# A change to a kernel

A Trainium2 kernel in Tile. Each change is traced through the code before it is run; then its result is given, and at the end why.

## The inputs

From the reference program:

~~~python
D_MODEL = 1024
BATCH = 1
SEQ = 512
DEPTH = 2
D_MIX = D_MODEL
CONV_DIM = D_MIX // 2
CONV_GROUPS = 8
CONV_WIDTH = 31
GLA_HEADS = 4
GLA_VAL_DIM = D_MIX // 2
GLA_HEAD_V = GLA_VAL_DIM // GLA_HEADS
GLA_KEY_DIM = GLA_VAL_DIM // 2
GLA_HEAD_K = GLA_KEY_DIM // GLA_HEADS
GATE_RANK = 16
GATE_TAU = 16.0
GLA_CHUNK = 64
IN_COLS = 2 * CONV_DIM + 2 * GLA_KEY_DIM + 2 * GLA_VAL_DIM + GATE_RANK
MEM_LEN = 256
X_HEADS = 4
X_HEAD_DIM = D_MODEL // X_HEADS
D_FF = int(math.ceil(8 * D_MODEL / 3 / 256) * 256)
DEEPNORM_ALPHA = (2 * DEPTH) ** 0.25
DEEPNORM_BETA = (8 * DEPTH) ** -0.25
LN_EPS = 1e-5
kernel_name = "hybrid_conv_gla_deepnorm_trunk"
_drawn_inputs = setup_inputs
def setup_inputs(seed: int = 0) -> dict:
    key = jax.random.key(seed)
    ks = jax.random.split(key, 24)
    nrm = lambda k, shape, scale: jax.random.normal(k, shape, jnp.float32) * scale
    gain = lambda k, shape: 1.0 + nrm(k, shape, 0.02)
    L = DEPTH
    return {
        "x": nrm(ks[0], (BATCH, SEQ, D_MODEL), 1.0),
        "mem": nrm(ks[1], (BATCH, MEM_LEN, D_MODEL), 1.0),
        "ln0_g": gain(ks[2], (D_MODEL,)),
        "ln0_b": nrm(ks[3], (D_MODEL,), 0.02),
        "w_in": nrm(ks[4], (L, D_MODEL, IN_COLS), D_MODEL ** -0.5),
        "w_a2": nrm(ks[5], (L, GATE_RANK, GLA_KEY_DIM), GATE_RANK ** -0.5),
        "b_a": nrm(ks[6], (L, GLA_KEY_DIM), 0.01),
        "conv_w": nrm(ks[7], (L, CONV_WIDTH, CONV_DIM), CONV_WIDTH ** -0.5),
        "conv_b": nrm(ks[8], (L, CONV_DIM), 0.02),
        "conv_ln_g": gain(ks[9], (L, CONV_DIM)),
        "conv_ln_b": nrm(ks[10], (L, CONV_DIM), 0.02),
        "gla_norm_g": gain(ks[11], (L, GLA_HEAD_V)),
        "w_mix_out": nrm(ks[12], (L, D_MIX, D_MODEL), DEEPNORM_BETA * D_MIX ** -0.5),
        "ln1_g": gain(ks[13], (L, D_MODEL)),
        "ln1_b": nrm(ks[14], (L, D_MODEL), 0.02),
        "w_xq": nrm(ks[15], (L, D_MODEL, D_MODEL), D_MODEL ** -0.5),
        "w_xkv": jnp.concatenate([
            nrm(ks[16], (L, D_MODEL, D_MODEL), D_MODEL ** -0.5),
            nrm(jax.random.fold_in(ks[16], 1), (L, D_MODEL, D_MODEL), DEEPNORM_BETA * D_MODEL ** -0.5)], axis=-1),
        "w_xo": nrm(ks[17], (L, D_MODEL, D_MODEL), DEEPNORM_BETA * D_MODEL ** -0.5),
        "ln2_g": gain(ks[18], (L, D_MODEL)),
        "ln2_b": nrm(ks[19], (L, D_MODEL), 0.02),
        "w_ffn_in": nrm(ks[20], (L, D_MODEL, 2 * D_FF), D_MODEL ** -0.5),
        "w_ffn_out": nrm(ks[21], (L, D_FF, D_MODEL), DEEPNORM_BETA * D_FF ** -0.5),
        "ln3_g": gain(ks[22], (L, D_MODEL)),
        "ln3_b": nrm(ks[23], (L, D_MODEL), 0.02),
    }
def setup_inputs(seed=0):
    import zlib
    import numpy as np
    out = dict(_drawn_inputs(seed))
    spreads = {}
    factors = {'b_a': 8.0, 'conv_b': 6.678, 'conv_ln_g': 24.45, 'conv_ln_b': 24.628, 'gla_norm_g': 21.96}
    for name, (base, spread) in spreads.items():
        noise = np.random.default_rng([zlib.crc32(name.encode()), seed]).standard_normal(out[name].shape)
        drawn = base * np.exp(spread * noise) if base else spread * noise
        out[name] = __import__('jax').numpy.asarray(drawn.astype(out[name].dtype))
    for name, factor in factors.items():
        out[name] = (out[name] * factor).astype(out[name].dtype)
    return out
~~~

## The kernel

This version passes the check below. Parts that the changes do not touch are left out, as marked.

~~~python
from contextlib import ExitStack
import numpy as np
import concourse.bacc as _bacc
import concourse.bass as bass
import concourse.tile as _tile
from concourse import mybir
from concourse._compat import with_exitstack
from concourse.bass_utils import run_bass_kernel_spmd
from concourse.masks import make_identity
F32 = mybir.dt.float32
F32R = mybir.dt.float32r
I32 = mybir.dt.int32
U8 = mybir.dt.uint8
AF = mybir.ActivationFunctionType
ALU = mybir.AluOpType
AX = mybir.AxisListType
P = 128
T = 512
D = 1024
L = 2
NT = T // P
NK = D // P
CD = 512
CW = 31
DFF = 2816
MEM = 256
CH = 64
RANK = 16
NCH = T // CH
XH = 4
ALPHA = (2 * L) ** 0.25
EPS = 1e-5
TAU = 16.0
QSCALE = 0.125
XSCALE = 1.0 / 16.0
RING = 4
NBLK = 15
RAW = 4
TMP = 4
EVB = 6
HP = 1500
NR = CW + 5
VS = (256.0 / 3.0) ** 2
BANKS = {"acc": 4, "tr": 2, "cv": 2}
@with_exitstack
def trunk(ctx: ExitStack, tc, a, out):
    nc = tc.nc
    PE, ACT, DVE, POOL = nc.tensor, nc.scalar, nc.vector, nc.gpsimd
    const = ctx.enter_context(tc.tile_pool(name="const", bufs=1))
    lay = ctx.enter_context(tc.tile_pool(name="lay", bufs=1))
    small = ctx.enter_context(tc.tile_pool(name="small", bufs=4))
    tmp = ctx.enter_context(tc.tile_pool(name="tmp", bufs=TMP))
    evp = ctx.enter_context(tc.tile_pool(name="evp", bufs=EVB))
    stage = ctx.enter_context(tc.tile_pool(name="stage", bufs=RAW))
    quad = ctx.enter_context(tc.tile_pool(name="quad", bufs=4))
    ring = ctx.enter_context(tc.tile_pool(name="ring", bufs=RING))
    blk = ctx.enter_context(tc.tile_pool(name="blk", bufs=NBLK))
    psum = ctx.enter_context(tc.tile_pool(name="psum", bufs=2, space=bass.MemoryType.PSUM))
    def f(ap):
        return ap.bitcast(F32)
    def bank(name, tag="acc"):
        return psum.tile([P, 512], F32, tag=tag, name=name, bufs=BANKS[tag])
    def block(shape, dt, name):
        return blk.tile(shape, dt, tag="b", name=name)
    def quarter(shape, name):
        return quad.tile(shape, F32, tag="s", name=name)
    ident = const.tile([P, P], F32, name="ident")
    make_identity(nc, ident)
    causal = const.tile([P, CH], U8, name="causal")
    causal_f = const.tile([P, CH], F32, name="causal_f")
    POOL.memset(causal_f, 1.0)
    for i in range(2):
        POOL.affine_select(
            out=causal_f[i * CH:(i + 1) * CH], in_=causal_f[i * CH:(i + 1) * CH], pattern=[[1, CH]], base=0,
            channel_multiplier=-1, compare_op=ALU.is_ge, fill=0.0,
        )
    DVE.tensor_copy(causal, causal_f)
    reset = const.tile([P, T], F32, name="reset")
    DVE.memset(reset, 1.0)
    DVE.memset(reset[:, 0::CH], 0.0)
    junk = const.tile([P, P], F32, name="junk")
    h = [const.tile([P, D], F32, name=f"h{i}") for i in range(NT)]
    def split(hi, lo, src, eng=DVE):
        ACT.activation(hi, src, AF.Copy)
        eng.tensor_sub(lo, src, f(hi))
    wlo = [[POOL, DVE], 0]
    def wlo_engines(*engs):
        wlo[0], wlo[1] = engs, 0
    def wlo_next():
        e = wlo[0][wlo[1] % len(wlo[0])]
        wlo[1] += 1
        return e
    def new_hT(name):
        return [[block([P, 4, T], F32R, f"hT{j}{i}_{name}") for i in range(2)] for j in range(2)]
    def mov_hT(hT):
        return lambda kt: (hT[0][kt // 4][:, kt % 4, :], hT[1][kt // 4][:, kt % 4, :])
    def wchunk(src, nk, ncol, name, resident=False):
        raw = stage.tile([P, 1024], F32, tag="raw", name=f"raw_{name}")
        rv = raw.rearrange("p (k c) -> p k c", k=nk)
        nc.sync.dma_start(rv, src.rearrange("(k p) c -> p k c", p=P))
        if resident:
            w = block([P, 2, 1024], F32R, f"w_{name}")
        else:
            w = ring.tile([P, 2, 1024], F32R, tag="w", name=f"w_{name}")
        split(w[:, 0, :], w[:, 1, :], raw, wlo_next())
        return (
            w[:, 0, :].rearrange("p (k c) -> p k c", k=nk),
            w[:, 1, :].rearrange("p (k c) -> p k c", k=nk),
        )
    def mm3(o, lh, ll, rh, rl, start, stop):
        PE.matmul(o, lh, rh, start=start, stop=False)
        PE.matmul(o, lh, rl, start=False, stop=False)
        PE.matmul(o, ll, rh, start=False, stop=stop)
    def rstd_of(v, n, name):
        y = small.tile([P, n], F32, tag=f"ny{n}", name=f"y_{name}")
        t = small.tile([P, n], F32, tag=f"nt{n}", name=f"t_{name}")
        s = small.tile([P, n], F32, tag=f"ns{n}", name=f"s_{name}")
        DVE.tensor_scalar(y.bitcast(I32), v.bitcast(I32), -0.5, 1597463007.0 - 2.0 ** 31, ALU.mult, ALU.add)
        def vyy():
            if n > 1:
                DVE.tensor_mul(t, y, v)
                DVE.tensor_mul(t, t, y)
            else:
                DVE.scalar_tensor_tensor(t, y, v, y, ALU.mult, ALU.mult)
# ... lines 125 to 130 left out
    def bcast_row(dst, src_row, n, q):
        q.dma_start(dst, src_row.unsqueeze(0).to_broadcast([P, n]))
    def load_gb(g, b, name, q=nc.sync):
        gb = block([P, 2, D], F32, f"gb_{name}")
        bcast_row(gb[:, 0, :], g, D, q)
        bcast_row(gb[:, 1, :], b, D, q)
        return gb
    def ln_stats(tt, name, n=2):
        return small.tile([P, n, 6], F32, tag=f"st{n}", name=f"st_{name}{tt}")
    def layer_norm(tt, st, gb, name, hT=None, store=None):
        ht = h[tt]
        mv = small.tile([P, 2], F32, tag="mv", name=f"mv_{name}{tt}")
        DVE.bn_aggr(mv, st)
        v = small.tile([P, 1], F32, tag="v", name=f"v_{name}{tt}")
        DVE.tensor_scalar(v, mv[:, 1:2], EPS, VS, ALU.add, ALU.mult)
        tail = store is not None and tt == NT - 1
        for i in range(2):
            s = slice(i * 512, (i + 1) * 512)
            DVE.scalar_tensor_tensor(
                ht[:, s], ht[:, s], mv[:, 0:1], gb[:, 0, s], ALU.subtract, ALU.mult)
        y = rstd_of(v, 1, f"{name}{tt}")
        for i in range(2):
            for c0 in range(i * 512, (i + 1) * 512, 256 if tail else 512):
                s = slice(c0, c0 + (256 if tail else 512))
                DVE.scalar_tensor_tensor(ht[:, s], ht[:, s], y, gb[:, 1, s], ALU.mult, ALU.add)
                if store is not None:
                    (nc.scalar if c0 % 512 else nc.sync).dma_start(store[:, s], ht[:, s])
            if hT is None:
                continue
            pt = bank(f"lt_{name}{tt}_{i}", tag="tr")
            for k in range(4):
                c = (i * 4 + k) * P
                PE.transpose(pt[:, k * P:(k + 1) * P], ht[:, c:c + P], ident)
            pv = pt.rearrange("p (k t) -> p k t", k=4)
            if callable(hT):
                hT(i, tt, pv)
                continue
            ts_ = slice(tt * P, (tt + 1) * P)
            split(hT[0][i][:, :, ts_], hT[1][i][:, :, ts_], pv)
    def proj_feat(w, mov, specs, name, n=T, halves=False):
        work = []
        for si, (c0, ncol, evac) in enumerate(specs):
# ... lines 173 to 176 left out
            work.append((kk, wcs, banks, evac))
        parts = [(0, n // 2), (n // 2, n)] if halves else [(0, n)]
        for t0, t1 in parts:
            for kk, wcs, banks, evac in work:
                for ci, (wh, wl) in enumerate(wcs):
                    for m, bk in enumerate(banks):
                        ms = slice(m * P, (m + 1) * P)
                        for k in range(kk):
                            kt = ci * kk + k
                            mh, ml = mov(kt)
                            mm3(bk[:, t0:t1], wh[:, k, ms], wl[:, k, ms], mh[:, t0:t1],
                                ml[:, t0:t1], kt == 0, kt == NK - 1)
                if t1 == n:
                    with tc.high_priority(offset=HP):
                        for m, bk in enumerate(banks):
                            evac(m, bk[:, :n])
    def proj_tok(w, mov, c0, evac, name, groups=((0, 1), (2, 3))):
        wcs = [wchunk(w[ci * 2 * P:(ci + 1) * 2 * P, c0:c0 + 512], 2, 512, f"{name}{ci}") for ci in range(4)]
        for grp in groups:
            banks = {tt: bank(f"pt_{name}_{tt}") for tt in grp}
            for ci, (wh, wl) in enumerate(wcs):
                for tt in grp:
                    tsl = slice(tt * P, (tt + 1) * P)
                    for k in range(2):
                        kt = ci * 2 + k
                        mh, ml = mov(kt)
                        mm3(banks[tt], mh[:, tsl], ml[:, tsl], wh[:, k, :], wl[:, k, :],
                            kt == 0, kt == NK - 1)
            with tc.high_priority(offset=HP):
                for tt in grp:
                    evac(tt, banks[tt])
            yield
    def run(gen):
        for _ in gen:
            pass
    def out_proj(w, stat, name, scale, norm=None, fin=False):
        nk = len(stat)
        wcs = [wchunk(w[k * P:(k + 1) * P, :], 1, D, f"{name}{k}", resident=k >= RING) for k in range(nk)]
        for tt in range(NT):
            tsl = slice(tt * P, (tt + 1) * P)
            last = tt == NT - 1
            cols = ((0, 512), (512, 768), (768, D)) if last and fin else ((0, 512), (512, D))
            bks = [bank(f"po_{name}_{tt}_{c}") for c in range(len(cols))]
            order = [(k, c) for c in range(len(cols)) for k in range(nk)] if last else \
                [(k, c) for k in range(nk) for c in range(len(cols))]
            for k, c in order:
                wh, wl = wcs[k]
                cs = slice(*cols[c])
                mm3(bks[c][:, :cols[c][1] - cols[c][0]], stat[k][0][:, tsl], stat[k][1][:, tsl],
                    wh[:, 0, cs], wl[:, 0, cs], k == 0, k == nk - 1)
            sw = 256 if last and fin else 512
            st = ln_stats(tt, name, D // sw) if norm is not None else None
            for c, (c0, c1) in enumerate(cols):
                DVE.scalar_tensor_tensor(h[tt][:, c0:c1], h[tt][:, c0:c1], scale, bks[c][:, :c1 - c0],
                                         ALU.mult, ALU.add)
                if norm is not None:
                    for x0 in range(c0, c1, sw):
                        DVE.bn_stats(st[:, x0 // sw, :], h[tt][:, x0:x0 + sw])
            if norm is not None:
                norm(tt, st)
    def add_into(dst, src):
        POOL.dma_start(dst, src, accum_op=ALU.add)
    class Quads:
        def __init__(self, name):
            self.name = name
            self.b = {(i, t): block([P, 2, 4, 256], F32R, f"B{i}{t}_{name}") for t in range(2) for i in range(2)}
            self.raw = {n: quarter([P, 4, 256], f"q{n}_{name}") for n in ("11", "21", "12")}
            self.d = {n: block([P, 2, 4, 256], F32R, f"{n}_{name}") for n in ("T3", "T1", "T2", "T4")}
            self.late = []
        def split_t(self, n, src, s, neg=False):
            hi, lo = self.d[n][:, 0, :, s], self.d[n][:, 1, :, s]
            if neg:
                ACT.activation(hi, src, AF.Copy, scale=-1.0)
                DVE.scalar_tensor_tensor(lo, src, -1.0, f(hi), ALU.mult, ALU.subtract)
            else:
                split(hi, lo, src)
        def take(self, i, tt, pv):
            s = slice((tt % 2) * P, (tt % 2 + 1) * P)
            b = self.b[i, tt // 2]
            r11, r21, r12 = (self.raw[n][:, :, s] for n in ("11", "21", "12"))
            split(b[:, 0, :, s], b[:, 1, :, s], pv)
            if tt < 2:
                ACT.activation((r11, r21)[i], pv, AF.Copy)
            elif i == 0:
                ACT.activation(r12, pv, AF.Copy)
                DVE.tensor_sub(r11, r11, pv)
                self.split_t("T1", r11, s)
            else:
                DVE.tensor_add(r11, r11, pv)
                DVE.tensor_sub(r12, pv, r12)
                def rest():
                    DVE.tensor_sub(r21, r11, r21)
                    self.split_t("T3", r12, s)
                    self.split_t("T2", r11, s, neg=True)
                    self.split_t("T4", r21, s)
                self.late.append(rest)
        def combine(self):
            for rest in self.late:
                rest()
            self.t = [self.d[n] for n in ("T3", "T1", "T2", "T4")]
    def load_quarter(w, kh, c0, name, raw=None):
        if raw is None:
            raw = stage.tile([P, 1024], F32, tag="raw", name=f"raw_{name}")
        nc.sync.dma_start(raw.rearrange("p (k c) -> p k c", k=4),
                          w[kh * 512:(kh + 1) * 512, c0:c0 + 256].rearrange("(k p) c -> p k c", p=P))
        return raw
    def split_quarter(raw, name):
        w = ring.tile([P, 2, 4, 256], F32R, tag="w", name=f"w_{name}")
        flat = w.rearrange("p j k c -> p j (k c)")
        split(flat[:, 0], flat[:, 1], raw)
        return w
    def swiglu_plain(w, q, j, ph, pl, name):
        ws = [[split_quarter(load_quarter(w, kh, c0, f"g{c0}{kh}_{name}"), f"g{c0}{kh}_{name}") for kh in range(2)]
              for c0 in (j * P, DFF + j * P)]
        banks = [[bank(f"pp_f{j}{g}{m}_{name}") for m in range(2)] for g in range(2)]
        for t in range(2):
            for g in range(2):
                for kh in range(2):
                    for m in range(2):
                        ms = slice(m * P, (m + 1) * P)
                        for k in range(4):
                            mm3(banks[g][m][:, t * 256:(t + 1) * 256], ws[g][kh][:, 0, k, ms], ws[g][kh][:, 1, k, ms],
                                q.b[kh, t][:, 0, k, :], q.b[kh, t][:, 1, k, :],
                                kh == 0 and k == 0, kh == 1 and k == 3)
        out = []
        with tc.high_priority(offset=HP):
            for m in range(2):
                sg = tmp.tile([P, T], F32, tag="t", name=f"sg{j}{m}_{name}")
                ACT.activation(sg, banks[0][m], AF.Silu)
                DVE.tensor_mul(sg, sg, banks[1][m])
                split(ph[:, m, :], pl[:, m, :], sg)
                out.append((ph[:, m, :], pl[:, m, :]))
        return out
    def swiglu_seven(w, q, j, ph, pl, i0, name):
        n = lambda s: f"{s}{j}_{name}"
        cg, cu = j * P, DFF + j * P
        s1, s2, s3 = (quarter([P, 1024], n(f"s{i}")) for i in range(1, 4))
        r11 = load_quarter(w, 0, cg, n("a11"))
        load_quarter(w, 0, cu, n("s1"), s1)
        r22 = load_quarter(w, 1, cu, n("a22"))
        r12 = load_quarter(w, 1, cg, n("a12"))
        w1 = split_quarter(r11, n("a11"))
        DVE.tensor_add(s3, s1, r11)
        add_into(s1, r22)
        DVE.tensor_add(s2, s1, r11)
        w7 = split_quarter(s3, n("s3"))
        w6 = split_quarter(s2, n("s2"))
        add_into(s2, r12)
        w2 = split_quarter(r12, n("a12"))
        w5 = split_quarter(s1, n("s1"))
        w3 = split_quarter(s2, n("s4"))
        w4 = split_quarter(r22, n("a22"))
        t3, t1, t2, t4 = q.t
        def product(wq, b, banks, start, stop):
            for m in range(2):
                ms = slice(m * P, (m + 1) * P)
                for k in range(4):
                    wh, wl, bh, bl = wq[:, 0, k, ms], wq[:, 1, k, ms], b[:, 0, k, :], b[:, 1, k, :]
                    o = banks[m][:, :256]
                    PE.matmul(o, wh, bh, start=start and k == 0, stop=False, skip_group_check=True)
                    PE.matmul(o, wh, bl, start=False, stop=False, skip_group_check=True)
                    PE.matmul(o, wl, bh, start=False, stop=stop and k == 3, skip_group_check=True)
        def banks_of(s, tag):
            return [bank(n(f"{s}{m}"), tag=tag) for m in range(2)]
        def two(pool, cols, tag, s):
            return [pool.tile([P, cols], F32, tag=tag, name=n(f"{s}{m}")) for m in range(2)]
        def copies(s):
            x = two(evp, 256, "e", s)
            for m in range(2):
                ACT.activation(x[m], X[m][:, lo], AF.Copy)
            return x
        lo, hi = slice(0, 256), slice(256, 512)
        X = banks_of("fx", "acc")
        product(w1, q.b[0, 0], X, True, False)
        with tc.high_priority(offset=HP):
            x = copies("x")
        W = banks_of("fw", "cv")
        product(w7, t3, W, True, False)
        product(w6, t2, X, False, False)
        with tc.high_priority(offset=HP):
            u2 = copies("u2")
        Y = banks_of("fy", "tr")
        product(w2, q.b[1, 0], Y, True, True)
        with tc.high_priority(offset=HP):
            sg = two(tmp, T, "t", "sg")
            for m in range(2):
                DVE.tensor_add(sg[m][:, lo], Y[m][:, lo], x[m])
                ACT.activation(sg[m][:, lo], sg[m][:, lo], AF.Silu)
        product(w5, t1, X, False, False)
        with tc.high_priority(offset=HP):
            u4 = copies("u4")
            uu = two(tmp, T, "t", "uu")
            for m in range(2):
                DVE.tensor_add(uu[m][:, hi], W[m][:, lo], u4[m])
        product(w3, q.b[1, 1], X, False, True)
        with tc.high_priority(offset=HP):
            for m in range(2):
                ACT.activation(sg[m][:, hi], X[m][:, lo], AF.Silu)
        product(w4, t4, W, False, True)
        out = []
        with tc.high_priority(offset=HP):
            for m in range(2):
                DVE.tensor_add(uu[m][:, lo], W[m][:, lo], u2[m])
            for m in range(2):
                DVE.scalar_tensor_tensor(sg[m], sg[m], -1.0, uu[m], ALU.mult, ALU.mult)
                split(ph[:, i0 + m, :], pl[:, i0 + m, :], sg[m])
                out.append((ph[:, i0 + m, :], pl[:, i0 + m, :]))
        return out
    def mem_T(name):
        mT = [block([P, NK, MEM], F32R, f"mT{j}_{name}") for j in range(2)]
        mraws = block([P, 2, D], F32, f"mem_{name}")
        for mt in range(2):
            nc.sync.dma_start(mraws[:, mt, :], a["mem"][0, mt * P:(mt + 1) * P, :])
        for mt in range(2):
            mraw = mraws[:, mt, :]
            for i in range(2):
                pt = bank(f"mt{mt}{i}_{name}", tag="tr")
                for k in range(4):
                    PE.transpose(pt[:, k * P:(k + 1) * P], mraw[:, (i * 4 + k) * P:(i * 4 + k + 1) * P], ident)
                ks, ms_ = slice(i * 4, i * 4 + 4), slice(mt * P, (mt + 1) * P)
                split(mT[0][:, ks, ms_], mT[1][:, ks, ms_], pt.rearrange("p (k t) -> p k t", k=4))
        return lambda kt: (mT[0][:, kt, :], mT[1][:, kt, :])
    def new_K(l):
        return [block([P, NK, MEM], F32R, f"KT{j}_{l}") for j in range(2)]
    def mem_K(l, mT, KT, pr):
        proj_feat(a["w_xkv"][l], mT,
                  [(pr * 256, 256, lambda m, ps: split(KT[0][:, pr * 2 + m, :], KT[1][:, pr * 2 + m, :], ps))],
                  f"xk{pr}_{l}", n=MEM)
    def new_V(l):
        return [block([P, 2, D], F32R, f"V{j}_{l}") for j in range(2)]
    def mem_V(l, mT, V, c):
        cs = slice(c * 512, (c + 1) * 512)
        run(proj_tok(a["w_xkv"][l], mT, D + c * 512,
                     lambda mt, ps: split(V[0][:, mt, cs], V[1][:, mt, cs], ps), f"xv{c}_{l}", groups=((0, 1),)))
    def load_x(*tts):
        for tt in tts:
            nc.sync.dma_start(h[tt], a["x"][0, tt * P:(tt + 1) * P, :])
    lnrow = const.tile([2 * NK, P], F32, name="lnrow")
    nc.scalar.dma_start(lnrow[0:NK, :], a["ln0_g"].rearrange("(k p) -> k p", p=P))
    nc.scalar.dma_start(lnrow[NK:2 * NK, :], a["ln0_b"].rearrange("(k p) -> k p", p=P))
    mT = mem_T("0")
    pl = bank("lncol_ps", tag="tr")
    PE.transpose(pl[:, :2 * NK], lnrow, ident[:2 * NK, :2 * NK])
    lncol = const.tile([P, 2 * NK], F32, name="lncol")
    DVE.tensor_copy(lncol, pl[:, :2 * NK])
    KT = new_K(0)
# ... lines 423 to 429 left out
    with tc.high_priority(offset=HP):
        for tt in range(NT):
# ... lines 432 to 434 left out
            mv = small.tile([P, 2], F32, tag="mv", name=f"mv_ln0{tt}")
            DVE.bn_aggr(mv, st)
            v0 = small.tile([P, 1], F32, tag="v", name=f"v_ln0{tt}")
            DVE.tensor_scalar(v0, mv[:, 1:2], EPS, VS, ALU.add, ALU.mult)
            y0 = rstd_of(v0, 1, f"ln0{tt}")
            b0 = small.tile([P, 1], F32, tag="b0", name=f"b_ln0{tt}")
            DVE.scalar_tensor_tensor(b0, mv[:, 0:1], -1.0, y0, ALU.mult, ALU.mult)
            ACT.activation(h[tt], h[tt], AF.Identity, scale=y0, bias=b0)
        for k in range(NK):
# ... lines 444 to 446 left out
            xf = tmp.tile([P, T], F32, tag="t", name=f"xf{k}")
            ACT.activation(xf, pt, AF.Identity, scale=lncol[:, k:k + 1], bias=lncol[:, NK + k:NK + k + 1])
            split(hT[0][k // 4][:, k % 4, :], hT[1][k // 4][:, k % 4, :], xf)
    def residual0():
        gb = load_gb(a["ln0_g"], a["ln0_b"], "ln0")
        for tt in range(NT):
            POOL.tensor_mul(h[tt], h[tt], gb[:, 0, :])
            POOL.tensor_add(h[tt], h[tt], gb[:, 1, :])
    w2 = lay.tile([6 * RANK, 256], F32R, name="w2")
    chan = lay.tile([P, 4, NR], F32, name="chan")
    for l in range(L):
        n_ = lambda s: f"{s}_{l}"
        w_in = a["w_in"][l]
        rows = stage.tile([NR, CD], F32, tag="raw", name=n_("rows"))
# ... lines 461 to 469 left out
        nba = lay.tile([P, 2], F32, name=n_("nba"), tag="nba")
# ... lines 471 to 482 left out
        dec = small.tile([P, 2, NCH], F32, tag="dec", name=n_("dec"), bufs=1)
        def conv_in(half):
            def ev_g(m, ps):
                ACT.activation(u[:, half * 2 + m, :], ps, AF.Sigmoid)
            def ev_a(m, ps):
                DVE.tensor_mul(u[:, half * 2 + m, :], u[:, half * 2 + m, :], ps)
            proj_feat(w_in, mov, [(CD + half * 256, 256, ev_g), (half * 256, 256, ev_a)], n_(f"c{half}"),
                      halves=half == 0 and l > 0)
        def conv_taps(half):
            cts = range(half * 2, half * 2 + 2)
            cv = {ct: bank(n_(f"cv{ct}"), tag="cv") for ct in cts}
            with tc.high_priority(offset=-100000):
                for s in range(CW):
                    for ct in cts:
# ... lines 497 to 499 left out
                        else:
                            DVE.scalar_tensor_tensor(cv[ct][:, s:], u[:, ct, :T - s], wj, cv[ct][:, s:], ALU.mult, ALU.add)
                for ct in cts:
                    ACT.activation(accs[ct // 2][:, ct % 2, :], cv[ct], AF.Copy)
        def gates():
            R2 = 2 * RANK
            wraw = stage.tile([P, 256 + NK * RANK], F32, tag="raw", name=n_("wa_raw"))
# ... lines 507 to 510 left out
            wa = tmp.tile([P, NK, 2, RANK], F32R, tag="t", name=n_("wa"))
            split(wa[:, :, 0, :], wa[:, :, 1, :], waraw)
            ACT.activation(w2, wraw[:3 * R2, :256], AF.Copy)
            DVE.tensor_sub(w2[2 * R2:], wraw[2 * R2:3 * R2, :256], f(w2[2 * R2:]))
            pal = bank(n_("al"))
            for kt in range(NK):
                for j in range(2):
                    PE.matmul(pal[:R2, :], wa[:, kt].rearrange("p j c -> p (j c)"), mov(kt)[j],
                              start=(kt == 0 and j == 0), stop=(kt == NK - 1 and j == 1))
            a_sb = tmp.tile([3 * R2, T], F32R, tag="t", name=n_("a_sb"))
            with tc.high_priority(offset=HP):
                ACT.activation(a_sb[:R2], pal[:R2], AF.Copy)
                ACT.activation(a_sb[2 * R2:], pal[:R2], AF.Copy)
                DVE.tensor_sub(a_sb[R2:2 * R2], pal[:R2], f(a_sb[:R2]))
            nl, ab, bc = qe, ke, dk[:, 1]
            for hp in range(2):
                pz = bank(n_(f"pz{hp}"), tag="tr")
                PE.matmul(pz, w2[:, hp * P:(hp + 1) * P], a_sb, start=True, stop=True)
                ACT.activation(nl[:, hp, :], pz, AF.Relu, bias=nba[:, hp:hp + 1], scale=-1.0)
                ACT.activation(ab[:, hp, :], pz, AF.Abs, bias=chan[:, hp, 34:35])
            ACT.activation(ab, ab, AF.Exp, scale=-1.0)
            ACT.activation(ab, ab, AF.Ln, bias=1.0)
            DVE.tensor_add(nl, nl, ab)
            for hp in range(2):
                DVE.tensor_tensor_scan(bc[:, hp, :], reset, nl[:, hp, :], 0.0, ALU.mult, ALU.add)
            ACT.activation(qe, bc, AF.Exp, scale=-1.0 / TAU)
            ACT.activation(ke, bc, AF.Exp, scale=1.0 / TAU)
            bcv = bc.rearrange("p h (n c) -> p (h n) c", c=CH)
            DVE.tensor_sub(kd.rearrange("p h (n c) -> p (h n) c", c=CH), bcv,
                           bcv[:, :, CH - 1:CH].to_broadcast([P, 2 * NCH, CH]))
            ACT.activation(kd, kd, AF.Exp, scale=1.0 / TAU)
            DVE.tensor_copy(dec, qe[:, :, CH - 1::CH])
        conv_in(0)
        if l > 0:
            mT = mem_T(f"{l}")
            KT = new_K(l)
# ... lines 547 to 550 left out
        def ev_q(m, ps):
            DVE.scalar_tensor_tensor(qe[:, m, :], ps, QSCALE, qe[:, m, :], ALU.mult, ALU.mult)
        def ev_k(m, ps):
            DVE.tensor_mul(ke[:, m, :], ps, ke[:, m, :])
            DVE.tensor_mul(kd[:, m, :], ps, kd[:, m, :])
        proj_feat(w_in, mov, [(1280, 256, ev_k), (1024, 256, ev_q)], n_("qk"))
        for hp in range(2):
            pt = bank(n_(f"kdt{hp}"), tag="tr")
            for tt in range(NT):
                PE.transpose(pt[:, tt * P:(tt + 1) * P], kd[:, hp, tt * P:(tt + 1) * P], ident)
            ACT.activation(kdT[:, hp].rearrange("p a b -> p (a b)"), pt, AF.Copy)
        if l == 0:
            residual0()
        v = block([P, NT, 512], F32, n_("v"))
        run(proj_tok(w_in, mov, 1536, lambda tt, ps: ACT.activation(v[:, tt, :], ps, AF.Copy), n_("v")))
        S = block([P, NCH, 2, P], F32, n_("S"))
        for g in range(2):
# ... lines 568 to 591 left out
        def conv_norm():
            for g in range(2):
                mv2 = small.tile([P, 2, 2], F32, tag="mv2", name=n_(f"mv2{g}"), bufs=2)
                v2 = small.tile([P, 2], F32, tag="v2", name=n_(f"v2{g}"), bufs=2)
                b2 = small.tile([P, 2], F32, tag="b2", name=n_(f"b2{g}"), bufs=2)
                pts = []
                for i in range(2):
# ... lines 599 to 603 left out
                    st = small.tile([P, 6], F32, tag="st1", name=n_(f"cst{tt}"))
# ... lines 605 to 615 left out
            for ct in range(4):
# ... lines 617 to 619 left out
                sl_ = tmp.tile([P, T], F32, tag="t", name=n_(f"csl{ct}"))
# ... lines 621 to 624 left out
        def ev_r(tt, ps):
            ACT.activation(gr[:, tt, :], ps, AF.Silu)
        gr = block([P, NT, 512], F32, n_("gr"))
        proj_r = proj_tok(w_in, mov, 2048, ev_r, n_("r"))
        def gla_pair(g):
# ... lines 630 to 665 left out
            ms = small.tile([P, 8], F32, tag="ms", name=n_(f"ms{g}"), bufs=2)
# ... lines 667 to 671 left out
            for ti in range(2):
                tt = g * 2 + ti
                tsl = slice(tt * P, (tt + 1) * P)
                og = tmp.tile([P, T], F32, tag="t", name=n_(f"og{tt}"))
# ... lines 676 to 686 left out
        V = new_V(l)
# ... lines 688 to 696 left out
        with tc.high_priority(offset=HP):
# ... lines 698 to 700 left out
        stat = [(cUh[:, i, :], cUl[:, i, :]) for i in range(4)] + [(cOh[:, i, :], cOl[:, i, :]) for i in range(4)]
# ... lines 702 to 707 left out
        oT = [(block([P, 4, T], F32R, n_(f"oTh{i}")), block([P, 4, T], F32R, n_(f"oTl{i}"))) for i in range(2)]
        def xq(hds, halves=False):
            qs = [block([P, 2, 2, T], F32R, n_(f"xq{hd}")) for hd in hds]
            proj_feat(w_q, mov, [(hd * 256, 256, lambda m, ps, q=q: split(q[:, 0, m, :], q[:, 1, m, :], ps))
                                 for hd, q in zip(hds, qs)], n_(f"xq{hds[0]}"), halves=halves)
            return qs
        def scores(hd, qh):
            pt_ = [bank(n_(f"pT{hd}_{m}"), tag="tr") for m in range(2)]
            for t2 in range(2):
# ... lines 717 to 724 left out
                mx = small.tile([P, 2], F32, tag="mx", name=n_(f"mx{hd}{t2}"))
                DVE.reduce_max(mx, s3, axis=AX.X)
                DVE.tensor_scalar(mx, mx, -XSCALE, None, ALU.mult)
                ssum = small.tile([P, 2], F32, tag="ss", name=n_(f"ss{hd}{t2}"))
                p_ = tmp.tile([P, 2, MEM], F32, tag="t", name=n_(f"p{hd}{t2}"))
# ... lines 730 to 733 left out
                for ti in range(2):
                    DVE.tensor_scalar(p_[:, ti, :], p_[:, ti, :], ssum[:, ti:ti + 1], None, ALU.mult)
                    tt = t2 * 2 + ti
                    for m in range(2):
                        PE.transpose(pt_[m][:, tt * P:(tt + 1) * P], p_[:, ti, m * P:(m + 1) * P], ident)
            PT = block([P, 2, 2, T], F32R, n_(f"PT{hd}"))
            for m in range(2):
                split(PT[:, 0, m, :], PT[:, 1, m, :], pt_[m])
            return PT
        def attn_out(hd, PT):
            oh, ol = oT[hd // 2]
            for e in range(2):
                po = bank(n_(f"o{hd}{e}"), tag="cv" if hd == XH - 1 else "acc")
                es = slice(hd * 256 + e * P, hd * 256 + (e + 1) * P)
                for m in range(2):
                    mm3(po, V[0][:, m, es], V[1][:, m, es], PT[:, 0, m, :], PT[:, 1, m, :], m == 0, m == 1)
                i = (hd % 2) * 2 + e
                split(oh[:, i, :], ol[:, i, :], po)
        q0, q1 = xq((0, 1), halves=True)
        pt0 = scores(0, q0)
        q2, = xq((2,))
# ... lines 755 to 762 left out
        gb2 = load_gb(a["ln2_g"][l], a["ln2_b"][l], n_("ln2"))
        stat = [(oT[i // 4][0][:, i % 4, :], oT[i // 4][1][:, i % 4, :]) for i in range(8)]
        quads = Quads(n_("ln2"))
        out_proj(a["w_xo"][l], stat, n_("xo"), ALPHA,
                 norm=lambda tt, st: layer_norm(tt, st, gb2, n_("ln2"), quads.take))
        quads.combine()
        w_fi, w_fo = a["w_ffn_in"][l], a["w_ffn_out"][l]
        for part, (j0, nj) in enumerate(((0, 8), (8, 8), (16, 6))):
            pT = []
            for j in range(j0, j0 + nj, 2):
                if (j - j0) % 4 == 0:
                    ph = block([P, 4, T], F32R, n_(f"ph{j}"))
                    pl = block([P, 4, T], F32R, n_(f"pl{j}"))
                if j == 0:
                    pT += swiglu_plain(w_fi, quads, j, ph, pl, f"{l}")
                else:
                    pT += swiglu_seven(w_fi, quads, j, ph, pl, (j - j0) % 4, f"{l}")
            norm = None
            if part == 2:
                gb3 = load_gb(a["ln3_g"][l], a["ln3_b"][l], n_("ln3"))
                hT = new_hT(n_("ln3")) if l < L - 1 else None
                def norm(tt, st):
                    layer_norm(tt, st, gb3, n_("ln3"), hT,
                               store=out[0, tt * P:(tt + 1) * P, :] if l == L - 1 else None)
            out_proj(w_fo[j0 * P:(j0 + nj) * P, :], pT, n_(f"fo{part}"), ALPHA if part == 0 else 1.0, norm=norm,
                     fin=part == 2 and l == L - 1)
_NAMES = [
    "x", "mem", "ln0_g", "ln0_b", "w_in", "w_a2", "b_a", "conv_w", "conv_b", "conv_ln_g", "conv_ln_b",
    "gla_norm_g", "w_mix_out", "ln1_g", "ln1_b", "w_xq", "w_xkv", "w_xo", "ln2_g", "ln2_b",
    "w_ffn_in", "w_ffn_out", "ln3_g", "ln3_b",
]
def kernel(**inputs):
    arrays = {n: np.ascontiguousarray(np.asarray(inputs[n])) for n in _NAMES}
    nc = _bacc.Bacc("TRN2", target_bir_lowering=False, num_devices=1, dynamic_dma_scratch_size=1024)
    aps = {
        n: nc.dram_tensor(n, list(v.shape), mybir.dt.from_np(v.dtype), kind="ExternalInput").ap()
        for n, v in arrays.items()
    }
    o = nc.dram_tensor("out_0_dram", [1, T, D], F32, kind="ExternalOutput")
    with _tile.TileContext(nc, schedule_with_timeline_sim=True) as tc:
        trunk(tc, aps, o.ap())
    r = run_bass_kernel_spmd(nc, [arrays], core_ids=[0])
    return r.results[0]["out_0_dram"]
~~~

## The check

Each version is built for the chip and then run in the instruction-level simulator with its race detector on. The run must end, and the outputs must be finite and agree with the reference within bounds. A version can fail by a data race, a semaphore race, a deadlock, NaN or inf, wrong values, a read of memory that it has not written, or a refusal by the build. The simulator fills memory that was never written with NaN and refuses most reads of bytes that still belong to an earlier tile. Tile gives a tile its slot at its first write; tiles of one tag take their slots in the order in which the code first writes them, while other ready work may be reordered; a deadlock over slots is found when the kernel is built.

## Change 1, to the kernel above

~~~diff
--- before.py
+++ after.py
@@ -34,10 +34,10 @@
 QSCALE = 0.125
 XSCALE = 1.0 / 16.0
 RING = 4
-NBLK = 15
-RAW = 4
+NBLK = 14
+RAW = 5
 TMP = 4
-EVB = 6
+EVB = 8
 HP = 1500
 NR = CW + 5
 VS = (256.0 / 3.0) ** 2
@@ -52,7 +52,7 @@
     tmp = ctx.enter_context(tc.tile_pool(name="tmp", bufs=TMP))
     evp = ctx.enter_context(tc.tile_pool(name="evp", bufs=EVB))
     stage = ctx.enter_context(tc.tile_pool(name="stage", bufs=RAW))
-    quad = ctx.enter_context(tc.tile_pool(name="quad", bufs=4))
+    quad = ctx.enter_context(tc.tile_pool(name="quad", bufs=5))
     ring = ctx.enter_context(tc.tile_pool(name="ring", bufs=RING))
     blk = ctx.enter_context(tc.tile_pool(name="blk", bufs=NBLK))
     psum = ctx.enter_context(tc.tile_pool(name="psum", bufs=2, space=bass.MemoryType.PSUM))
@@ -75,9 +75,6 @@
             channel_multiplier=-1, compare_op=ALU.is_ge, fill=0.0,
         )
     DVE.tensor_copy(causal, causal_f)
-    reset = const.tile([P, T], F32, name="reset")
-    DVE.memset(reset, 1.0)
-    DVE.memset(reset[:, 0::CH], 0.0)
     junk = const.tile([P, P], F32, name="junk")
     h = [const.tile([P, D], F32, name=f"h{i}") for i in range(NT)]
     def split(hi, lo, src, eng=DVE):
@@ -209,9 +206,9 @@
     def run(gen):
         for _ in gen:
             pass
-    def out_proj(w, stat, name, scale, norm=None, fin=False):
+    def out_proj(w, stat, name, scale, norm=None, fin=False, nring=RING):
         nk = len(stat)
-        wcs = [wchunk(w[k * P:(k + 1) * P, :], 1, D, f"{name}{k}", resident=k >= RING) for k in range(nk)]
+        wcs = [wchunk(w[k * P:(k + 1) * P, :], 1, D, f"{name}{k}", resident=k >= nring) for k in range(nk)]
         for tt in range(NT):
             tsl = slice(tt * P, (tt + 1) * P)
             last = tt == NT - 1
@@ -241,15 +238,10 @@
             self.name = name
             self.b = {(i, t): block([P, 2, 4, 256], F32R, f"B{i}{t}_{name}") for t in range(2) for i in range(2)}
             self.raw = {n: quarter([P, 4, 256], f"q{n}_{name}") for n in ("11", "21", "12")}
-            self.d = {n: block([P, 2, 4, 256], F32R, f"{n}_{name}") for n in ("T3", "T1", "T2", "T4")}
-            self.late = []
-        def split_t(self, n, src, s, neg=False):
-            hi, lo = self.d[n][:, 0, :, s], self.d[n][:, 1, :, s]
-            if neg:
-                ACT.activation(hi, src, AF.Copy, scale=-1.0)
-                DVE.scalar_tensor_tensor(lo, src, -1.0, f(hi), ALU.mult, ALU.subtract)
-            else:
-                split(hi, lo, src)
+            self.t = [None] * 4
+        def new_t(self, i):
+            self.t[i] = block([P, 2, 4, 256], F32R, f"T{i}_{self.name}")
+            return self.t[i]
         def take(self, i, tt, pv):
             s = slice((tt % 2) * P, (tt % 2 + 1) * P)
             b = self.b[i, tt // 2]
@@ -260,20 +252,23 @@
             elif i == 0:
                 ACT.activation(r12, pv, AF.Copy)
                 DVE.tensor_sub(r11, r11, pv)
-                self.split_t("T1", r11, s)
+                t1 = self.t[2] or self.new_t(2)
+                split(t1[:, 0, :, s], t1[:, 1, :, s], r11)
             else:
                 DVE.tensor_add(r11, r11, pv)
                 DVE.tensor_sub(r12, pv, r12)
-                def rest():
-                    DVE.tensor_sub(r21, r11, r21)
-                    self.split_t("T3", r12, s)
-                    self.split_t("T2", r11, s, neg=True)
-                    self.split_t("T4", r21, s)
-                self.late.append(rest)
         def combine(self):
-            for rest in self.late:
-                rest()
-            self.t = [self.d[n] for n in ("T3", "T1", "T2", "T4")]
+            t2, t4, t3 = (self.raw[n].rearrange("p k t -> p (k t)") for n in ("11", "21", "12"))
+            hi, lo = ([], [])
+            for i in (0, 1, 3):
+                d = self.new_t(i).rearrange("p j k t -> p j (k t)")
+                hi.append(d[:, 0])
+                lo.append(d[:, 1])
+            ACT.activation(hi[0], t2, AF.Copy, scale=-1.0)
+            DVE.scalar_tensor_tensor(lo[0], t2, -1.0, f(hi[0]), ALU.mult, ALU.subtract)
+            split(hi[1], lo[1], t3)
+            DVE.tensor_sub(t4, t2, t4)
+            split(hi[2], lo[2], t4)
     def load_quarter(w, kh, c0, name, raw=None):
         if raw is None:
             raw = stage.tile([P, 1024], F32, tag="raw", name=f"raw_{name}")
@@ -285,48 +280,10 @@
         flat = w.rearrange("p j k c -> p j (k c)")
         split(flat[:, 0], flat[:, 1], raw)
         return w
-    def swiglu_plain(w, q, j, ph, pl, name):
-        ws = [[split_quarter(load_quarter(w, kh, c0, f"g{c0}{kh}_{name}"), f"g{c0}{kh}_{name}") for kh in range(2)]
-              for c0 in (j * P, DFF + j * P)]
-        banks = [[bank(f"pp_f{j}{g}{m}_{name}") for m in range(2)] for g in range(2)]
-        for t in range(2):
-            for g in range(2):
-                for kh in range(2):
-                    for m in range(2):
-                        ms = slice(m * P, (m + 1) * P)
-                        for k in range(4):
-                            mm3(banks[g][m][:, t * 256:(t + 1) * 256], ws[g][kh][:, 0, k, ms], ws[g][kh][:, 1, k, ms],
-                                q.b[kh, t][:, 0, k, :], q.b[kh, t][:, 1, k, :],
-                                kh == 0 and k == 0, kh == 1 and k == 3)
-        out = []
-        with tc.high_priority(offset=HP):
-            for m in range(2):
-                sg = tmp.tile([P, T], F32, tag="t", name=f"sg{j}{m}_{name}")
-                ACT.activation(sg, banks[0][m], AF.Silu)
-                DVE.tensor_mul(sg, sg, banks[1][m])
-                split(ph[:, m, :], pl[:, m, :], sg)
-                out.append((ph[:, m, :], pl[:, m, :]))
-        return out
-    def swiglu_seven(w, q, j, ph, pl, i0, name):
+    def swiglu_pair(w, q, j, pT, early, name):
         n = lambda s: f"{s}{j}_{name}"
         cg, cu = j * P, DFF + j * P
-        s1, s2, s3 = (quarter([P, 1024], n(f"s{i}")) for i in range(1, 4))
-        r11 = load_quarter(w, 0, cg, n("a11"))
-        load_quarter(w, 0, cu, n("s1"), s1)
-        r22 = load_quarter(w, 1, cu, n("a22"))
-        r12 = load_quarter(w, 1, cg, n("a12"))
-        w1 = split_quarter(r11, n("a11"))
-        DVE.tensor_add(s3, s1, r11)
-        add_into(s1, r22)
-        DVE.tensor_add(s2, s1, r11)
-        w7 = split_quarter(s3, n("s3"))
-        w6 = split_quarter(s2, n("s2"))
-        add_into(s2, r12)
-        w2 = split_quarter(r12, n("a12"))
-        w5 = split_quarter(s1, n("s1"))
-        w3 = split_quarter(s2, n("s4"))
-        w4 = split_quarter(r22, n("a22"))
-        t3, t1, t2, t4 = q.t
+        lo, hi = slice(0, 256), slice(256, 512)
         def product(wq, b, banks, start, stop):
             for m in range(2):
                 ms = slice(m * P, (m + 1) * P)
@@ -345,23 +302,40 @@
             for m in range(2):
                 ACT.activation(x[m], X[m][:, lo], AF.Copy)
             return x
-        lo, hi = slice(0, 256), slice(256, 512)
+        r11 = load_quarter(w, 0, cg, n("a11"))
+        r12 = load_quarter(w, 1, cg, n("a12"))
+        w1 = split_quarter(r11, n("a11"))
+        w2 = split_quarter(r12, n("a12"))
         X = banks_of("fx", "acc")
         product(w1, q.b[0, 0], X, True, False)
         with tc.high_priority(offset=HP):
             x = copies("x")
-        W = banks_of("fw", "cv")
-        product(w7, t3, W, True, False)
+        Y = banks_of("fy", "cv" if early else "tr")
+        product(w2, q.b[1, 0], Y, True, True)
+        with tc.high_priority(offset=HP):
+            glo = two(evp, 256, "e", "g")
+            for m in range(2):
+                DVE.tensor_add(glo[m], Y[m][:, lo], x[m])
+                ACT.activation(glo[m], glo[m], AF.Silu)
+        yield
+        t2, t3, t1, t4 = q.t
+        s1, s2 = (quarter([P, 1024], n(f"s{i}")) for i in range(1, 3))
+        load_quarter(w, 0, cu, n("s1"), s1)
+        r22 = load_quarter(w, 1, cu, n("a22"))
+        DVE.tensor_add(r11, s1, r11)
+        DVE.tensor_add(s2, r11, r22)
+        add_into(s1, r22)
+        w6 = split_quarter(s2, n("s2"))
+        add_into(r12, s2)
+        w7 = split_quarter(r11, n("s3"))
+        w5 = split_quarter(s1, n("s1"))
+        w3 = split_quarter(r12, n("s4"))
+        w4 = split_quarter(r22, n("a22"))
         product(w6, t2, X, False, False)
         with tc.high_priority(offset=HP):
             u2 = copies("u2")
-        Y = banks_of("fy", "tr")
-        product(w2, q.b[1, 0], Y, True, True)
-        with tc.high_priority(offset=HP):
-            sg = two(tmp, T, "t", "sg")
-            for m in range(2):
-                DVE.tensor_add(sg[m][:, lo], Y[m][:, lo], x[m])
-                ACT.activation(sg[m][:, lo], sg[m][:, lo], AF.Silu)
+        W = banks_of("fw", "cv")
+        product(w7, t3, W, True, False)
         product(w5, t1, X, False, False)
         with tc.high_priority(offset=HP):
             u4 = copies("u4")
@@ -370,18 +344,19 @@
                 DVE.tensor_add(uu[m][:, hi], W[m][:, lo], u4[m])
         product(w3, q.b[1, 1], X, False, True)
         with tc.high_priority(offset=HP):
+            sg = two(tmp, T, "t", "sg")
             for m in range(2):
                 ACT.activation(sg[m][:, hi], X[m][:, lo], AF.Silu)
         product(w4, t4, W, False, True)
-        out = []
+        ph, pl = pT
         with tc.high_priority(offset=HP):
             for m in range(2):
                 DVE.tensor_add(uu[m][:, lo], W[m][:, lo], u2[m])
             for m in range(2):
-                DVE.scalar_tensor_tensor(sg[m], sg[m], -1.0, uu[m], ALU.mult, ALU.mult)
-                split(ph[:, i0 + m, :], pl[:, i0 + m, :], sg[m])
-                out.append((ph[:, i0 + m, :], pl[:, i0 + m, :]))
-        return out
+                for s, g in ((lo, glo[m]), (hi, sg[m][:, hi])):
+                    DVE.scalar_tensor_tensor(sg[m][:, s], g, -1.0, uu[m][:, s], ALU.mult, ALU.mult)
+                split(ph[:, m, :], pl[:, m, :], sg[m])
+        yield
     def mem_T(name):
         mT = [block([P, NK, MEM], F32R, f"mT{j}_{name}") for j in range(2)]
         mraws = block([P, 2, D], F32, f"mem_{name}")
@@ -531,6 +506,9 @@
             ACT.activation(ab, ab, AF.Exp, scale=-1.0)
             ACT.activation(ab, ab, AF.Ln, bias=1.0)
             DVE.tensor_add(nl, nl, ab)
+            reset = tmp.tile([P, T], F32, tag="t", name=n_("reset"))
+            POOL.memset(reset, 1.0)
+            POOL.memset(reset[:, 0::CH], 0.0)
             for hp in range(2):
                 DVE.tensor_tensor_scan(bc[:, hp, :], reset, nl[:, hp, :], 0.0, ALU.mult, ALU.add)
             ACT.activation(qe, bc, AF.Exp, scale=-1.0 / TAU)
@@ -765,18 +743,23 @@
         quads = Quads(n_("ln2"))
         out_proj(a["w_xo"][l], stat, n_("xo"), ALPHA,
                  norm=lambda tt, st: layer_norm(tt, st, gb2, n_("ln2"), quads.take))
-        quads.combine()
         w_fi, w_fo = a["w_ffn_in"][l], a["w_ffn_out"][l]
         for part, (j0, nj) in enumerate(((0, 8), (8, 8), (16, 6))):
-            pT = []
+            pT, pairs = [], []
             for j in range(j0, j0 + nj, 2):
                 if (j - j0) % 4 == 0:
                     ph = block([P, 4, T], F32R, n_(f"ph{j}"))
                     pl = block([P, 4, T], F32R, n_(f"pl{j}"))
-                if j == 0:
-                    pT += swiglu_plain(w_fi, quads, j, ph, pl, f"{l}")
-                else:
-                    pT += swiglu_seven(w_fi, quads, j, ph, pl, (j - j0) % 4, f"{l}")
+                i = slice((j - j0) % 4, (j - j0) % 4 + 2)
+                pairs.append(swiglu_pair(w_fi, quads, j, (ph[:, i], pl[:, i]), j < 4, f"{l}"))
+                pT += [(ph[:, i.start + m, :], pl[:, i.start + m, :]) for m in range(2)]
+            if part == 0:
+                next(pairs[0])
+                next(pairs[1])
+                quads.combine()
+            for p in pairs:
+                for _ in p:
+                    pass
             norm = None
             if part == 2:
                 gb3 = load_gb(a["ln3_g"][l], a["ln3_b"][l], n_("ln3"))
@@ -785,7 +768,8 @@
                     layer_norm(tt, st, gb3, n_("ln3"), hT,
                                store=out[0, tt * P:(tt + 1) * P, :] if l == L - 1 else None)
             out_proj(w_fo[j0 * P:(j0 + nj) * P, :], pT, n_(f"fo{part}"), ALPHA if part == 0 else 1.0, norm=norm,
-                     fin=part == 2 and l == L - 1)
+                     fin=part == 2 and l == L - 1,
+                     nring=2 if part == 2 and l < L - 1 else RING)
 _NAMES = [
     "x", "mem", "ln0_g", "ln0_b", "w_in", "w_a2", "b_a", "conv_w", "conv_b", "conv_ln_g", "conv_ln_b",
     "gla_norm_g", "w_mix_out", "ln1_g", "ln1_b", "w_xq", "w_xkv", "w_xo", "ln2_g", "ln2_b",
~~~

### Trace

1. The diff, hunk by hunk.
- Constants: `NBLK` 15 to 14, `RAW` 4 to 5, `EVB` 6 to 8, `quad` bufs 4 to 5.
- `reset` leaves `const`; it becomes a `tmp` tile (tag "t") in `gates`, filled by `POOL.memset`.
- `out_proj` gains `nring`; chunks with `k >= nring` use blocks (tag "b"), the others the ring.
- `Quads`: the T blocks are made lazily, T1 in `take`, the other three in `combine`, in whole-tile instructions.
- `swiglu_plain` is gone. `swiglu_pair` is a generator with two yields: first X, x, Y, glo, then the other five products. It touches tags raw, w, s, e, t and banks acc, cv, tr.
- The driver starts pairs 0 and 1 of part 0, calls `combine`, then runs all pairs. Part 2 of layer 0 passes `nring=2`.

2. Space. A block is 2048 fp32 = 8192 B; a raw or quad slot is 4096 B; an "e" slot is 1024 B; `reset` was 2048 B in `const`. The change is -8192 + 4096 + 2048 + 4096 - 2048 = 0 B. The printed pools hold exactly what they held, so the total does not move.

3. `reset` in `gates`. Are both writes before the scan? `POOL.memset(reset, 1.0)`, then the strided memset to 0.0, then `DVE.tensor_tensor_scan(bc..., reset, ...)`. The tile is in SBUF, legal for Pool, and Tile orders the overlapping accesses. The "t" tiles printed in `gates` are `wa`, `a_sb` and `reset`, three of `TMP` = 4.

4. T operands. Does the index order match? `combine` fills `self.t[0]` from -raw11, `[1]` from raw12 and `[3]` from raw21 after `DVE.tensor_sub(t4, t2, t4)`; `[2]` is T1 from `take`. The reader is `t2, t3, t1, t4 = q.t`, evaluated after the first yield. For the first two pairs the resume comes after `quads.combine()`, so none is None. At tt=2 and tt=3 with i=0, T1 gets columns 0:128 and 128:256. All bytes are written before use.

5. Weight sums. Old s3 = a21+a11 is now `r11`. Old s2 = s1+r22+r11 is now `tensor_add(s2, r11, r22)` with the new `r11`: the same sum. `add_into(s1, r22)` comes after the read of s1. `add_into(r12, s2)` gives a12+s2, as before; `w2` was split from `r12` earlier. Values agree. The accumulating DMA is on Pool, where the Trainium skill's DMA page puts accumulation.

6. Small tags. After both early halves, raw holds r11 and r12 twice, 4; pair 0's r22 is the fifth of 5. Pair 1's r22 can follow once pair 0's is split and added. Quad at pair 0's resume: q11, q21, q12, s1, s2 = 5 of 5. "e": glo of two pairs is 4, plus u2 and u4 of pair 0 = 8 of 8. "t": uu 2 and sg 2 = 4 of 4. These all fit.

7. Banks. X of pairs 0 and 1 takes all 4 acc banks and stays open. Y of the early pairs is in cv; it is released by the glo add, so W of pair 0 can follow in cv. Pair 0's last X read frees two acc banks for pair 2. No circle appears here.

8. Blocks in `out_proj` of xo. oT holds 4, gb2 1, residents k=4..7 4, q.b 4, T1 1: 14 of 14 when `take(0, 2)` writes T1. It fits exactly. T0, T1 and T3 of the list come in `combine`, when oT, gb2 and the residents can retire.

9. Blocks in `out_proj` fo0, the next question. Which blocks live past part 0? The products name `q.b[0, 0]`, `q.b[1, 0]`, `q.b[1, 1]` and the four T blocks, and parts 1 and 2 read all seven again. `q.b[0, 1]` is read by no product now, so it retires after `take`. That is 7.
Part 0 has j = 0, 2, 4, 6; ph and pl are made at j=0 and j=4: 4 blocks, giving 11. `pT` has 8 entries, so nk = 8. `nring` is `RING` = 4 for part 0, so k = 4, 5, 6, 7 are resident: 4 blocks. The sum is 15.

10. Is the old count consistent? Before, `q.b[0, 1]` was read only by `swiglu_plain` (kh=0, t=1) at j=0, so it was dead by fo0. The old peak was also 7 + 4 + 4 = 15, and `NBLK` was 15: it fitted exactly. Now it is 15 against 14.

11. Can one of the 14 held blocks retire before chunk 7 needs its slot? Chunks 4, 5 and 6 take slots 12, 13, 14. Chunk 7's first write, in `split(w[:, 0, :], ...)`, waits. Candidates:
- ph0, pl0, ph4, pl4 are read as `stat[k][..][:, tsl]` for every tt up to 3. For tt=0 the group closes at k=7, on the missing chunk. tt=0 and tt=1 take two acc banks each, all 4 of `BANKS["acc"]`; those banks retire only after the `scalar_tensor_tensor` that follows k=7. tt=2 and tt=3 therefore cannot get banks, and the last readers of ph and pl never run.
- Chunks 4, 5, 6 are also read up to tt=3.
- The seven quad blocks retire after part 2's pairs. Could those run first? Part 1's w1 is a ring tile, written in tag order after fo0's chunks 0..3, which fill all `RING` = 4 slots until tt=3. So their readers cannot go ahead.
No candidate retires. Chunk 7 waits for a slot, the slot for tt=3, tt=3 for an acc bank, and the bank for chunk 7.

12. Does reordering help? Priorities move only ready work, and first writes of tag "b" keep the code's order, so ph4 and pl4 precede the residents. The circle holds on every schedule, in layer 0 already.

13. Remaining place: part 2, layer 0, `nring=2`, nk = 6: residents k=2..5 4, ph/pl 4, gb3 1, hT 4 = 13. The seven quad blocks have had their last reads. That place fits. Part 1 repeats fo0's count of 15.

14. Weighing. Operands, sums, small tags, banks and bytes close. The block count at fo0 does not: 15 blocks must live together in 14 slots, and the old constant matched 15 exactly. Unprinted parts lie in other phases and cannot lower this count. The forecast is a deadlock over slots of tag "b", found when the kernel is built, ahead of any value being computed.

Verdict before the run: it deadlocks (chance of passing: 4 in 100).

### Result

The version deadlocked.

~~~text
DeadlockException: Deadlock detected!
Tile w_fo0_07_4410 (needed by I-4411, InstActivation from kernel.py::81) is waiting for a slot of tag 'b' of pool 'blk' (bufs=14); all of that tag's slots are held by B00_ln2_0_2975, B10_ln2_0_2976, B11_ln2_0_2978, T0_ln2_0_3531, T1_ln2_0_3532, T2_ln2_0_3278, T3_ln2_0_3533, ph0_0_3383, ph4_0_3385, pl0_0_3384, pl4_0_3386, w_fo0_04_4395, w_fo0_05_4400, w_fo0_06_4405.
Tile w_a118_0_4629 (needed by I-4630, InstActivation from kernel.py::81) is waiting for a slot of tag 'w' of pool 'ring' (bufs=4); all of that tag's slots are held by w_fo0_00_4375, w_fo0_01_4380, w_fo0_02_4385, w_fo0_03_4390.
Tile raw_a1210_0_4871 (needed by I-4872, InstDMACopy from kernel.py::275) is waiting for a slot of tag 'raw' of pool 'stage' (bufs=5); all of that tag's slots are held by raw_a1110_0_4869, raw_a118_0_4625, raw_a128_0_4627, raw_a228_0_4700, raw_fo0_07_4408.
Tile po_fo0_0_2_0_4517 (needed by I-4519, InstMatmult from kernel.py::108) is waiting for a slot of tag 'acc' of pool 'psum' (bufs=4); all of that tag's slots are held by po_fo0_0_0_0_4413, po_fo0_0_0_1_4414, po_fo0_0_1_0_4465, po_fo0_0_1_1_4466.
If the tiles on a line above must be live at the same time, raise bufs= for their tag or give some of them another tag.
  line 786, in kernel: with _tile.TileContext(nc, schedule_with_timeline_sim=True) as tc:
~~~

## Trying a fix

Steps 9 to 11 found this: `w_fo0_07` wants a fifteenth tag 'b' slot with bufs=14 all held. The ring and acc lines are the rest of the circle. A repair must house that chunk outside `blk`, in fo1 too; two idle quad slots equal one block.

~~~diff
--- before.py
+++ after.py
@@ -92,16 +92,20 @@
     def mov_hT(hT):
         return lambda kt: (hT[0][kt // 4][:, kt % 4, :], hT[1][kt // 4][:, kt % 4, :])
-    def wchunk(src, nk, ncol, name, resident=False):
+    def wchunk(src, nk, ncol, name, resident=False, spare=False):
         raw = stage.tile([P, 1024], F32, tag="raw", name=f"raw_{name}")
         rv = raw.rearrange("p (k c) -> p k c", k=nk)
         nc.sync.dma_start(rv, src.rearrange("(k p) c -> p k c", p=P))
-        if resident:
-            w = block([P, 2, 1024], F32R, f"w_{name}")
+        if spare:
+            wh, wl = [quad.tile([P, 1024], F32R, tag="s", name=f"w{j}_{name}") for j in "hl"]
         else:
-            w = ring.tile([P, 2, 1024], F32R, tag="w", name=f"w_{name}")
-        split(w[:, 0, :], w[:, 1, :], raw, wlo_next())
+            if resident:
+                w = block([P, 2, 1024], F32R, f"w_{name}")
+            else:
+                w = ring.tile([P, 2, 1024], F32R, tag="w", name=f"w_{name}")
+            wh, wl = w[:, 0, :], w[:, 1, :]
+        split(wh, wl, raw, wlo_next())
         return (
-            w[:, 0, :].rearrange("p (k c) -> p k c", k=nk),
-            w[:, 1, :].rearrange("p (k c) -> p k c", k=nk),
+            wh.rearrange("p (k c) -> p k c", k=nk),
+            wl.rearrange("p (k c) -> p k c", k=nk),
         )
     def mm3(o, lh, ll, rh, rl, start, stop):
@@ -207,7 +211,8 @@
         for _ in gen:
             pass
-    def out_proj(w, stat, name, scale, norm=None, fin=False, nring=RING):
+    def out_proj(w, stat, name, scale, norm=None, fin=False, nring=RING, spare=False):
         nk = len(stat)
-        wcs = [wchunk(w[k * P:(k + 1) * P, :], 1, D, f"{name}{k}", resident=k >= nring) for k in range(nk)]
+        wcs = [wchunk(w[k * P:(k + 1) * P, :], 1, D, f"{name}{k}", resident=k >= nring,
+                      spare=spare and k == nk - 1) for k in range(nk)]
         for tt in range(NT):
             tsl = slice(tt * P, (tt + 1) * P)
@@ -770,5 +775,5 @@
             out_proj(w_fo[j0 * P:(j0 + nj) * P, :], pT, n_(f"fo{part}"), ALPHA if part == 0 else 1.0, norm=norm,
                      fin=part == 2 and l == L - 1,
-                     nring=2 if part == 2 and l < L - 1 else RING)
+                     nring=2 if part == 2 and l < L - 1 else RING, spare=part < 2)
 _NAMES = [
     "x", "mem", "ln0_g", "ln0_b", "w_in", "w_a2", "b_a", "conv_w", "conv_b", "conv_ln_g", "conv_ln_b",
~~~

In fo0 and fo1, seven quad blocks, four of ph and pl and three residents make 14 of 14. The last chunk's halves take two of five 4096 B quad slots; s1 and s2 of the next pair bring that to four. No byte is added. The remaining risk is layer 1, whose mixing phase is partly left out and may not fit in 14 blocks; layer 0 got past its own. Chance of passing: 77 in 100.

The patched version passed the check.

The pass confirms that 14 blocks suffice once the last chunk of fo0 and fo1 has its halves in quad slots, and settles the try's worry about layer 1 for the check; the patched version was not run on a chip. The patch cures the fault and keeps `NBLK` at 14. It gives up two of five quad slots until tt=3. The fo1 use was not tested alone. The word "must" in the try is too strong: the count would also be met if one of the fifteen blocks retired earlier or a fifteenth slot were found.

## Why change 1 failed

The deciding rule is that tiles which must live together need a slot each: a tile keeps its slot until its last use has run, and here every such use waits behind the tile that has none. The message states the wait and its fourteen holders; that none of them can retire first comes from the code. Before the change the peak was the same 15, and `NBLK = 15` protected these lines.

On a chip. The build stops while the instructions are being ordered, so no program exists and nothing reaches a chip.

The trace in hindsight. The forecast was right, and by the real cause. Step 9 decided it, step 10 checked its count against the old constant, and step 11 closed the circle through the 'acc' banks and the ring.

Step 8 is false in a detail. It puts the fourteenth block at the T1 write in `take(0, 2)`. There `q.b[1, 1]` is not yet written, because `take(1, 2)` writes it afterwards, so 13 blocks are held at that write. The peak of 14 comes with `q.b[1, 1]`, and the step's conclusion that it fits stands.

Step 13's second place, part 1 at 15, was not reached in the failing version. In the patched version part 1 needs 14, since its last chunk also leaves the blocks.

The deadlock itself shows nothing about the values argued in steps 4 and 5; the patched version leaves those lines as they were, and its outputs agreed with the reference.

To carry over. When a change lowers the slots of a tag or keeps more of its tiles alive, recount the tiles of that tag that live together wherever a new one is first written. In this kernel that includes every `out_proj`, where what later parts still read, the products and the resident weight chunks add up. Then ask whether any holder's last use can run before the waiting tile is written.
